# A change to a kernel

A Trainium2 kernel in raw Bass. Each change is traced through the code before it is run; then its result is given, and at the end why.

## The inputs

From the reference program:

~~~python
D_MODEL = 1024
BATCH = 1
SEQ = 2048
DEPTH = 1
HEAD_DIM = 64
MIX_WIDTH = D_MODEL
RWKV_WIDTH = MIX_WIDTH // 2
ATTN_WIDTH = MIX_WIDTH - RWKV_WIDTH
RWKV_HEADS = RWKV_WIDTH // HEAD_DIM
ATTN_Q_HEADS = ATTN_WIDTH // HEAD_DIM
ATTN_KV_HEADS = 2
ATTN_GROUP = ATTN_Q_HEADS // ATTN_KV_HEADS
DECAY_LORA = 64
ICLR_LORA = 64
GATE_LORA = 128
N_DIRS = 2
WINDOW = 128
BLOCK = 128
REL_BUCKETS = 32
REL_MAX_DIST = 128
D_FF = ((8 * D_MODEL // 3 + 127) // 128) * 128
CONV_WIDTH = 3
NORM_EPS = 1e-6
LNX_EPS = 64e-5
RWKV_SPLITS = [RWKV_WIDTH, 2 * RWKV_WIDTH, 3 * RWKV_WIDTH,
               3 * RWKV_WIDTH + DECAY_LORA, 3 * RWKV_WIDTH + DECAY_LORA + ICLR_LORA]
RWKV_COLS = 3 * RWKV_WIDTH + DECAY_LORA + ICLR_LORA + GATE_LORA
KV_COLS = ATTN_KV_HEADS * HEAD_DIM
ATTN_COLS = ATTN_WIDTH + 2 * KV_COLS
N_IN = RWKV_COLS + ATTN_COLS
kernel_name = "hybrid_rwkv7_swa_convglu_encoder"
_drawn_inputs = setup_inputs
def setup_inputs(seed: int = 0) -> dict:
    key = jax.random.key(seed)
    ks = jax.random.split(key, 26)
    L, C = DEPTH, RWKV_WIDTH
    nrm = lambda k, shape, s: jax.random.normal(k, shape, jnp.float32) * s
    return {
        "x": nrm(ks[0], (BATCH, SEQ, D_MODEL), 1.0),
        "g_mix": 1.0 + nrm(ks[1], (L, D_MODEL), 0.02),
        "w_in": nrm(ks[2], (L, D_MODEL, N_IN), D_MODEL ** -0.5),
        "mu_prev": jax.random.uniform(ks[3], (L, RWKV_COLS), jnp.float32, 0.0, 0.5),
        "mu_next": jax.random.uniform(ks[4], (L, RWKV_COLS), jnp.float32, 0.0, 0.5),
        "w0": jax.random.uniform(ks[5], (L, N_DIRS, C), jnp.float32, -6.5, -1.0),
        "w2": nrm(ks[6], (L, N_DIRS, DECAY_LORA, C), 0.1),
        "a0": nrm(ks[7], (L, N_DIRS, C), 0.3),
        "a2": nrm(ks[8], (L, N_DIRS, ICLR_LORA, C), 0.5 * ICLR_LORA ** -0.5),
        "g2": nrm(ks[9], (L, GATE_LORA, C), GATE_LORA ** -0.5),
        "k_k": 0.85 + nrm(ks[10], (L, C), 0.05),
        "k_a": 1.0 + nrm(ks[11], (L, C), 0.05),
        "r_k": nrm(ks[12], (L, RWKV_HEADS, HEAD_DIM), 0.1),
        "lnx_w": 1.0 + nrm(ks[13], (L, C), 0.02),
        "lnx_b": nrm(ks[14], (L, C), 0.01),
        "q_gain": 1.0 + nrm(ks[15], (L, HEAD_DIM), 0.02),
        "k_gain": 1.0 + nrm(ks[16], (L, HEAD_DIM), 0.02),
        "rel_bias": nrm(ks[17], (REL_BUCKETS, ATTN_Q_HEADS), 0.3),
        "sink": nrm(ks[18], (L, ATTN_Q_HEADS), 0.5),
        "w_out": nrm(ks[19], (L, MIX_WIDTH, D_MODEL), MIX_WIDTH ** -0.5),
        "g_ffn": 1.0 + nrm(ks[20], (L, D_MODEL), 0.02),
        "w_up": nrm(ks[21], (L, D_MODEL, 2 * D_FF), D_MODEL ** -0.5),
        "conv_w": nrm(ks[22], (L, CONV_WIDTH, 2 * D_FF), CONV_WIDTH ** -0.5),
        "conv_b": nrm(ks[23], (L, 2 * D_FF), 0.01),
        "w_down": nrm(ks[24], (L, D_FF, D_MODEL), D_FF ** -0.5),
    }
def setup_inputs(seed=0):
    import zlib
    import numpy as np
    out = dict(_drawn_inputs(seed))
    spreads = {}
    factors = {'g_mix': 3.504,
     'w2': 4.276,
     'lnx_w': 28.062,
     'lnx_b': 60.821,
     'q_gain': 8.0,
     'k_gain': 8.0,
     'rel_bias': 7.87,
     'sink': 8.0,
     'g_ffn': 12.647,
     'conv_b': 24.917}
    for name, (base, spread) in spreads.items():
        noise = np.random.default_rng([zlib.crc32(name.encode()), seed]).standard_normal(out[name].shape)
        drawn = base * np.exp(spread * noise) if base else spread * noise
        out[name] = __import__('jax').numpy.asarray(drawn.astype(out[name].dtype))
    for name, factor in factors.items():
        out[name] = (out[name] * factor).astype(out[name].dtype)
    return out
~~~

## The kernel

This version passes the check below. Parts that the changes do not touch are left out, as marked.

~~~python
from contextlib import ExitStack
import numpy as np
import concourse.bass as bass
from concourse import mybir
ALU = mybir.AluOpType
ACT = mybir.ActivationFunctionType
AX_X = mybir.AxisListType.X
F32 = mybir.dt.float32
F32R = mybir.dt.float32r
P = 128
T = 2048
DM = 1024
KD = DM // P
NT = 512
TN = T // NT
# ... lines 16 to 19 left out
AH = 8
L = 64
NCH = T // L
NB = T // P
FT = 22
# ... lines 25 to 31 left out
    at, out = 0, {}
# ... lines 33 to 58 left out
def semaphores(nc, ctx, phase, names):
    return {n: ctx.enter_context(nc.semaphore(f"{phase}_{n}")) for n in names}
# ... lines 61 to 63 left out
def product(pe, out, w_hi, w_lo, x_hi, x_lo, start, stop):
    pe.matmul(out, w_hi, x_hi, start=start, stop=False)
    pe.matmul(out, w_hi, x_lo, start=False, stop=False)
    return pe.matmul(out, w_lo, x_hi, start=False, stop=stop)
def part_product(pe, out, w_hi, w_lo, x_hi, x_lo, start, stop):
    pe.matmul(out, w_hi, x_hi, start=start, stop=False, skip_group_check=True)
    pe.matmul(out, w_hi, x_lo, start=False, stop=False, skip_group_check=True)
    return pe.matmul(out, w_lo, x_hi, start=False, stop=stop, skip_group_check=True)
# ... lines 72 to 79 left out
    half = AH // 2
# ... lines 81 to 84 left out
def first_block(nc, K):
    QK = AH // 2 + 1
    MT = QK + 1
# ... lines 88 to 92 left out
        sb = lambda n, s, t=F32: ctx.enter_context(nc.sbuf_tensor("first_" + n, s, t))
        ps = lambda n, s: ctx.enter_context(nc.psum_tensor("first_" + n, s, F32))
        S = semaphores(nc, ctx, "first", [
            "const_in", "rb_in", "ones_set", "bias_row", "bias_copied", "bias_out", "gained"]
            + [f"x_in{k}" for k in range(KD)] + ["q_saved0", "q_saved1", "q_in", "bias_in"]
            + ["x_squared", "x_summed", "x_rooted", "x_inverted", "scaled", "high", "low",
               "w_in0", "w_in1", "w_hi", "w_lo", "projected", "copied", "squared", "summed", "rooted", "inverted", "normed",
               "turned", "v_copied"])
        xt = sb("xt", [P, KD, NT])
# ... lines 102 to 104 left out
        w_hi = sb("w_hi", [P, 2, KD, P], F32R)
        w_lo = sb("w_lo", [P, 2, KD, P], F32R)
# ... lines 107 to 118 left out
        onehot, outside, row = early[0:32, 0:512], early[0:1, 512:1024], early[0:AH, 1024:1536]
        toks = lambda n: slice(n * NT, (n + 1) * NT)
        is_qk = lambda g: g >= 0 and g % MT < QK
        qk_count = lambda g: g // MT * QK + min(g % MT, QK)
        def done(eng, name, n):
            if n > 0:
                eng.wait_ge(S[name], n)
# ... lines 126 to 235 left out
                def split(g):
                    done(act, f"w_in{g % 2}", 16 * (g // 2 + 1))
                    done(act, "projected", g - 1)
                    nc.scalar.copy(w_hi[:, g % 2], w[:, g % 2]).then_inc(S["w_hi"], 1)
# ... lines 240 to 271 left out
                def body(g, n, m):
                    if g + 1 < ITEMS:
                        split(g + 1)
                    if g >= 1:
                        head_root(g - 1) if is_qk(g - 1) else copy_v(g - 1)
                    if n + 1 < TN:
                        if m in (1, 2):
                            squares(n + 1, range(4 * (m - 1), 4 * m))
                        elif m >= 4:
                            high(n + 1, HIGH[m])
                    take(g)
                    if n + 1 < TN and m == 2:
                        root(n + 1)
# ... lines 285 to 293 left out
                def split(g):
                    done(pool, "w_hi", g + 1)
                    tt(w_lo[:, g % 2], w[:, g % 2], w_hi[:, g % 2].bitcast(F32), ALU.subtract).then_inc(
                        S["w_lo"], 1)
                split(0)
                scale(0, range(KD))
                def body(g, n, m):
                    if g + 1 < ITEMS:
                        split(g + 1)
                    if n + 1 < TN and m >= 3:
                        scale(n + 1, SCALE[m])
# ... lines 305 to 310 left out
                def low(n, ks):
                    for k in ks:
                        done(dve, "high", n * KD + k + 1)
                        nc.vector.scalar_tensor_tensor(
                            out=K.h_lo[:, k, toks(n)], in0=xt[:, k], scalar=K.vec("g_mix", k),
                            in1=K.h_hi[:, k, toks(n)].bitcast(F32), op0=ALU.mult,
                            op1=ALU.subtract).then_inc(S["low"], 1)
# ... lines 318 to 336 left out
                def body(g, n, m):
                    if n + 1 < TN and m == 3:
                        invert(n + 1)
                    if n + 1 < TN and m >= 4:
                        low(n + 1, HIGH[m])
                    if g >= 1 and is_qk(g - 1):
                        normed(g - 1)
# ... lines 344 to 348 left out
def attention_block(nc, K):
    HH = AH // 2
    HW = HH // 2
# ... lines 352 to 357 left out
        sb = lambda n, s: ctx.enter_context(nc.sbuf_tensor("attention_" + n, s, F32))
        ps = lambda n, s: ctx.enter_context(nc.psum_tensor("attention_" + n, s, F32))
        S = semaphores(nc, ctx, "attention", [
            "q_in0", "q_in1", "w_in", "w_hi", "w_lo", "sink_set", "end_sink", "scored", "biased", "exped", "inverted",
            "scaled_pool", "scaled_dve", "turned", "copied_even", "copied_odd", "weighed", "out_copied",
            "out_saved0", "out_saved1"])
# ... lines 364 to 381 left out
        def done(eng, name, n):
            if n > 0:
                eng.wait_ge(S[name], n)
# ... lines 385 to 479 left out
                def copy(i, b, h):
                    if i % 2 == 0:
                        copy_turned(act, nc.scalar.copy, i, b, "copied_even")
# ... lines 483 to 488 left out
                def split(i, b, h):
                    if i == ITEMS - 1:
                        done(act, "w_in", 16)
                        nc.scalar.copy(K.rwkv_hi[:, :, :], K.rwkv_w[:, :, :]).then_inc(S["w_hi"], 1)
# ... lines 493 to 525 left out
                def copy(i, b, h):
                    if i % 2:
                        copy_turned(dve, nc.vector.tensor_copy, i, b, "copied_odd")
# ... lines 529 to 531 left out
                def split(i, b, h):
                    if i == ITEMS - 1:
                        done(dve, "w_hi", 1)
                        nc.vector.tensor_tensor(K.rwkv_lo[:, :, :], K.rwkv_w[:, :, :], K.rwkv_hi[:, :, :].bitcast(F32),
                                                ALU.subtract).then_inc(S["w_lo"], 1)
# ... lines 537 to 541 left out
        sb = lambda n, s, t=F32: ctx.enter_context(nc.sbuf_tensor("rwkv_project_" + n, s, t))
        S = semaphores(nc, ctx, "rwkv_project", ["padded", "keep_a", "keep_set", "w_in", "w_hi", "w_lo"]
                       + [f"{n}{b}" for b in range(2)
                          for n in ("projected", "copied", "mixed0", "mixed1", "mixed2", "stored")]
                       + ["lora_copied", "lora_in", "w0_in"])
        w_hi = [K.rwkv_hi, sb("w_hi1", [P, KD, P], F32R)]
        w_lo = [K.rwkv_lo, sb("w_lo1", [P, KD, P], F32R)]
# ... lines 549 to 556 left out
        store = K.rkv.rearrange("c p m t -> p m c t")
# ... lines 558 to 564 left out
                sp.sem_inc(S["w_in"], 16)
# ... lines 566 to 607 left out
                def split(m, b):
                    act.wait_ge(S["w_in"], m * 16 + 16)
                    nc.scalar.copy(w_hi[b][:, :, :], w[:, :, :]).then_inc(S["w_hi"], 1)
                act.sem_inc(S["w_hi"], 1)
# ... lines 612 to 634 left out
                def split(m, b):
                    dve.wait_ge(S["w_hi"], m + 1)
                    nc.vector.tensor_tensor(w_lo[b][:, :, :], w[:, :, :], w_hi[b][:, :, :].bitcast(F32),
                                            ALU.subtract).then_inc(S["w_lo"], 1)
                dve.sem_inc(S["w_lo"], 1)
# ... lines 640 to 672 left out
GATE = {n: slice(RU * j, RU * j + RU) for j, n in enumerate(GATES)}
# ... lines 674 to 683 left out
        sb = lambda n, s: ctx.enter_context(nc.sbuf_tensor("gates_" + n, s, F32))
        ps = lambda n, s: ctx.enter_context(nc.psum_tensor("gates_" + n, s, F32))
        S = semaphores(nc, ctx, "gates", [
            "tok_lora", "iclr_lora", "ss", "csum", "sig", "iclr", "sq", "log", "inv", "row", "kk", "b1",
            "ones", "less", "csum_out", "keep", "kd", "kn", "w_in", "k_in0", "k_in1", "saved0", "saved1"])
        lora = K.lora
        tri = sb("tri", [P, 2, P])
        row = sb("row", [P, T])
# ... lines 692 to 706 left out
        def done(eng, name, n):
            if n > 0:
                eng.wait_ge(S[name], n)
# ... lines 710 to 848 left out
                    nc.vector.tensor_copy(row[0:64, at], K.xw[0:64, at]).then_inc(S["row"], 1)
# ... lines 850 to 885 left out
def recurrence_block(nc, K):
    LAG = 8
    RING = LAG + 1
    GROUP = 4
    NG = NCH // GROUP
    BL = 32
    PARTS = (0.31, 0.62, 0.93, 1.0)
    SLOTS = range(-LAG - 1, NCH)
# ... lines 894 to 897 left out
        def sb(n, *s):
            return [ctx.enter_context(nc.sbuf_tensor(f"rec_{n}{d}", [P, *s], F32)) for d in range(2)]
        def one(n, *s):
            return ctx.enter_context(nc.sbuf_tensor("rec_" + n, [P, *s], F32))
        S = {}
# ... lines 903 to 921 left out
        toks = sb("toks", RU, 2, L)
# ... lines 923 to 930 left out
        low = sb("low", RU, L)
# ... lines 932 to 940 left out
        bank = [[ctx.enter_context(nc.psum_tensor(f"rec_bank{j}{d}", [P, RU, P], F32)) for j in range(4)]
                for d in range(2)]
# ... lines 943 to 953 left out
        def done(eng, name, d, n):
            if n > 0:
                eng.wait_ge(S[name][d], n)
# ... lines 957 to 1011 left out
                def store(c):
                    for d in DIRS:
                        done(sp, "y_copied", d, c + 1)
                        sp.dma_start(K.y_dirs[d, at_chunk(c, d)],
                                     ys[d][:, c % 2].rearrange("p m t -> p (m t)")).then_inc(
                            S[parity("y", c)][d], 16)
# ... lines 1018 to 1357 left out
def mix_block(nc, K):
    CN = NT // L
    EARLY = 6
    LATE = 2
    SLOTS = TN * KD
    with ExitStack() as ctx:
        sb = lambda n, s, t=F32: ctx.enter_context(nc.sbuf_tensor("mix_" + n, s, t))
        ps = lambda n, s: ctx.enter_context(nc.psum_tensor("mix_" + n, s, F32))
        S = semaphores(nc, ctx, "mix", [
            "g2_in", "w_in0", "w_in1", "w_hi", "w_lo", "y_in", "k_in", "v_in", "a_in", "x_in0", "x_in1", "x_in2",
            "saved0", "saved1", "saved2", "both", "key0", "mean", "centred", "squared", "key1",
            "square_mean", "dot", "gate", "log", "inv", "norm0", "bonus", "with_bonus", "gated", "hi", "lo",
            "used", "summed", "added", "x_squared", "gathered", "total", "total_root", "total_inv",
            "x0_in", "x1_in", "h", "h_hi", "h_lo", "up_w_in", "up_w_hi", "up_w_lo", "ahead"])
        sb("below", [P, K.consts.shape[1]])
        w_hi = sb("w_hi", [P, KD, KD, P], F32R)
        w_lo = sb("w_lo", [P, KD, KD, P], F32R)
        hi = sb("hi", [P, KD, NT], F32R)
        lo = sb("lo", [P, KD, NT], F32R)
        xt = sb("x", [P, 3, NT])
        x_sq = sb("x_sq", [P, 2, NT])
        total = sb("total", [P, NT])
# ... lines 1380 to 1390 left out
        ORDER = list(range(RU, KD)) + list(range(RU))
        slots = range(-EARLY - 1, SLOTS)
        first = lambda n: -EARLY if n == 0 else (n - 1) * KD + LATE
        item_at = {first(n) + u: (n * RU + u, n, u) for n in range(TN) for u in range(RU)}
        toks = lambda n: slice(n * NT, (n + 1) * NT)
# ... lines 1396 to 1405 left out
        def done(eng, name, n):
            if n > 0:
                eng.wait_ge(S[name], n)
# ... lines 1409 to 1413 left out
        with nc.Block() as block:
            @block.sync
            def _(sp):
# ... lines 1417 to 1430 left out
                def load_keys(n, at, rkv, gat):
                    done(sp, "dot", n * RU)
                    for d in range(2):
                        cols = GATE[f"kd_{d}"]
# ... lines 1435 to 1445 left out
                def load_next(n):
                    x2 = K.x2_dram.rearrange("m p t -> p m t")
# ... lines 1448 to 1478 left out
            def _(pe):
# ... lines 1480 to 1525 left out
                def up_ahead(i, to):
                    done(pe, "up_w_lo", i)
                    done(pe, "h_lo", i * HALF)
                    a_hi, a_lo, b_hi, b_lo = up_operand(K, i)
# ... lines 1530 to 1540 left out
            def _(act):
# ... lines 1542 to 1598 left out
            def _(pool):
# ... lines 1600 to 1620 left out
            def _(dve):
# ... lines 1622 to 1626 left out
                def low(n):
                    for i, k in enumerate(ORDER):
                        done(dve, "hi", n * KD + i + 1)
                        if k >= RU:
                            op = tt(lo[:, k], attn[:, k - RU], hi[:, k].bitcast(F32), ALU.subtract)
                        else:
                            op = tt(by_chunk(lo[:, k]), y[:, 0, :, k], by_chunk(hi[:, k].bitcast(F32)),
                                    ALU.subtract)
                        op.then_inc(S["lo"], 1)
# ... lines 1636 to 1700 left out
def up_block(nc, K):
    G = 2 * FT
    HALF = KD // 2
    with ExitStack() as ctx:
        S = semaphores(nc, ctx, "up", [f"p{i}" for i in UP_PARTS] + [f"a_hi{i}" for i in UP_PARTS]
                       + [f"a_lo{i}" for i in UP_PARTS] + [f"b_hi{i}" for i in UP_PARTS]
                       + [f"b_lo{i}" for i in UP_PARTS]
                       + ["a11_in", "a12_in", "a21_in", "a22_in", "s1_sum", "s2_sum", "s3_sum", "s4_sum",
                          "t1_sum", "t2_sum", "t3_sum", "t4_sum", "s1", "u2", "u4", "c11", "c12", "c21", "c22",
                          "tap0_g", "tap1_g", "tap2_g", "tap0_v", "tap1_v", "tap2_v", "sig", "gated", "out",
# ... lines 1711 to 1715 left out
        bank = lambda i: K.up_p[:, i]
# ... lines 1717 to 1719 left out
        count = lambda g: 2 * NT + 1 if second(g) else 2 * NT - 1
        here = lambda g: 1 if second(g) else 2
        cols = lambda g, shift=0: slice(here(g) + shift, here(g) + shift + count(g))
# ... lines 1723 to 1727 left out
        def done(eng, name, n):
            if n > 0:
                eng.wait_ge(S[name], n)
# ... lines 1731 to 1737 left out
        with nc.Block() as block:
            @block.sync
            def _(sp):
# ... lines 1741 to 1754 left out
                def load_second():
                    x2 = K.x2_dram.rearrange("m p t -> p m t")
# ... lines 1757 to 1764 left out
                def store(g):
                    done(sp, "out", g + 1)
                    first = 2 * NT - 1 if second(g) else 0
                    sp.dma_start(K.act_out[g % FT][:, first:first + count(g)], con[:, 1, 0:count(g)]).then_inc(
                        S["saved"], 16)
# ... lines 1770 to 1783 left out
            def _(pe):
                def part(i, g, to, start):
                    n = second(g)
                    done(pe, f"a_lo{i}", g if i <= 2 else g + 1)
                    a_hi, a_lo, b_hi, b_lo = up_operand(K, i)
# ... lines 1789 to 1813 left out
            def _(act):
                copy = nc.scalar.copy
# ... lines 1816 to 1830 left out
                def part_high(i, n):
                    parts_free(act, i, n)
                    for c in range(2):
                        if i in (6, 7):
                            done(act, {6: "t2_sum", 7: "t3_sum"}[i], 2 * n + c + 1)
                            of = K.b_sum[i][:, chunk(c)]
                        elif i in (1, 2):
                            done(act, "h", 16)
                            of = stage[:, 2 * (i - 1), chunk(c)]
                        elif i == 3:
                            done(act, "h", 16 * n)
                            of = stage[:, 3, chunk(c)]
                        elif i == 5:
                            done(act, "t1_sum", 2 * n + c + 1)
                            of = stage[:, 1, chunk(c)]
                        else:
                            done(act, "t4_sum", 2 * n + c + 1)
                            of = stage[:, 0, chunk(c)]
                        copy(K.b_hi[i][:, chunk(c)], of).then_inc(S[f"b_hi{i}"], 1)
                def s1(g):
                    done(act, "p1", g)
                    done(act, "c11", g)
                    copy(s1_sb[:, :], bank(UP_X[g % 2])).then_inc(S["s1"], 1)
                def u2(g):
                    done(act, "p6", g + 1)
                    done(act, "c21", g)
                    copy(u2_sb[:, :], bank(UP_X[g % 2])).then_inc(S["u2"], 1)
                def u4(g):
                    done(act, "p5", g + 1)
                    done(act, "c22", g)
                    copy(u4_sb[:, :], bank(UP_X[g % 2])).then_inc(S["u4"], 1)
                def c12(g):
                    done(act, "p3", g + 1)
                    done(act, "gated", g)
                    done(act, "kept", g)
                    copy(raw[:, 0, T1], bank(UP_X[g % 2])).then_inc(S["c12"], 1)
                def tap0(half, g):
# ... lines 1868 to 1878 left out
                    nc.scalar.activation(con[:, half, 0:count(g)], raw[:, half, cols(g)], ACT.Identity,
                                         scale=cw(1, half, g), bias=cb(half, g)).then_inc(S[f"tap0_{c}"], 1)
                def sigmoid(g):
                    done(act, "tap2_g", g + 1)
                    done(act, "kept", g + 1)
                    nc.scalar.activation(raw[:, 0, cols(g)], con[:, 0, 0:count(g)], ACT.Sigmoid).then_inc(S["sig"], 1)
# ... lines 1885 to 1928 left out
            def _(pool):
                nc.gpsimd.memset(raw[:, :, 1:2 + 2 * NT + 1:2 * NT + 1], 0.0).then_inc(S["padded"], 1)
                for g in range(G):
                    if second(g):
                        done(pool, "gated", g)
                        done(pool, "tap2_v", g)
                        nc.gpsimd.tensor_copy(raw[:, :, 0:2], halo[:, g % FT]).then_inc(S["kept"], 1)
                    else:
                        done(pool, "c12", g + 1)
                        done(pool, "c22", g + 1)
                        nc.gpsimd.tensor_copy(halo[:, g % FT], raw[:, :, 2 * NT:2 * NT + 2]).then_inc(S["kept"], 1)
            @block.vector
            def _(dve):
                tt = nc.vector.tensor_tensor
                stt = nc.vector.scalar_tensor_tensor
                add, sub = ALU.add, ALU.subtract
                def s3_sum(g):
# ... lines 1946 to 1948 left out
                    tt(K.a_sum[7][:, :, :], A["11"], A["21"], sub).then_inc(S["s3_sum"], 1)
                def s2_sum(g):
# ... lines 1951 to 1953 left out
                    tt(K.a_sum[6][:, :, :], A["22"], K.a_sum[7][:, :, :], sub).then_inc(S["s2_sum"], 1)
                def s4_sum(g):
                    done(dve, "a_lo2", g)
                    done(dve, "s2_sum", g + 1)
                    tt(A["12"], A["12"], K.a_sum[6][:, :, :], sub).then_inc(S["s4_sum"], 1)
                def s1_sum(g):
                    done(dve, "p5", g)
                    tt(K.a_sum[5][:, :, :], A["21"], A["22"], add).then_inc(S["s1_sum"], 1)
                def low(i, g, of):
                    done(dve, f"a_hi{i}", g if i <= 2 else g + 1)
                    if i == 6:
                        done(dve, "s4_sum", g + 1)
                    if i == 7:
                        done(dve, "s2_sum", g + 1)
                    tt(K.a_lo[i][:, :, :], of, f32(K.a_hi[i][:, :, :]), sub).then_inc(S[f"a_lo{i}"], 1)
                def summed_low(i, g):
                    low(i, g, K.a_sum[i][:, :, :])
                def t3_sum(n, c):
                    parts_free(dve, 7, n)
                    done(dve, "h", 16 * n)
                    tt(K.b_sum[7][:, chunk(c)], stage[:, 3, chunk(c)], stage[:, 1, chunk(c)], sub).then_inc(
                        S["t3_sum"], 1)
                def t2_sum(n, c):
                    parts_free(dve, 6, n)
                    done(dve, "t3_sum", 2 * n + c + 1)
                    tt(K.b_sum[6][:, chunk(c)], K.b_sum[7][:, chunk(c)], stage[:, 0, chunk(c)], add).then_inc(
                        S["t2_sum"], 1)
                def t1_sum(n, c):
                    tt(stage[:, 1, chunk(c)], stage[:, 1, chunk(c)], stage[:, 0, chunk(c)], sub).then_inc(
                        S["t1_sum"], 1)
                def t4_sum(n, c):
                    done(dve, "t2_sum", 2 * n + c + 1)
                    done(dve, "t1_sum", 2 * n + c + 1)
                    done(dve, "b_lo1", 2 * n)
                    tt(stage[:, 0, chunk(c)], stage[:, 2, chunk(c)], K.b_sum[6][:, chunk(c)], sub).then_inc(
                        S["t4_sum"], 1)
                def part_low(i, n, c):
# ... lines 1991 to 1995 left out
                    of = (K.b_sum[i][:, chunk(c)] if i >= 6 else
                          stage[:, {1: 0, 2: 2, 3: 3, 4: 0, 5: 1}[i], chunk(c)])
                    tt(K.b_lo[i][:, chunk(c)], of, f32(K.b_hi[i][:, chunk(c)]), sub).then_inc(S[f"b_lo{i}"], 1)
# ... lines 1999 to 2005 left out
                def c11(g):
                    done(dve, "p2", g)
                    done(dve, "s1", g + 1)
                    done(dve, "gated", g)
                    tt(raw[:, 0, T0], bank(UP_Z), s1_sb[:, :], add).then_inc(S["c11"], 1)
                def c22(g):
                    done(dve, "p7", g + 1)
                    done(dve, "u4", g + 1)
                    done(dve, "kept", g)
                    tt(raw[:, 1, T1], bank(UP_Y[g % 2]), u4_sb[:, :], add).then_inc(S["c22"], 1)
                def c21(g):
                    done(dve, "p4", g + 1)
                    done(dve, "u2", g + 1)
                    tt(raw[:, 1, T0], bank(UP_Y[g % 2]), u2_sb[:, :], add).then_inc(S["c21"], 1)
                def taps(half, g):
                    c = "gv"[half]
                    to = con[:, half, 0:count(g)]
                    done(dve, f"tap0_{c}", g + 1)
                    stt(out=to, in0=raw[:, half, cols(g, -1)], scalar=cw(0, half, g), in1=to, op0=ALU.mult,
                        op1=ALU.add).then_inc(S[f"tap1_{c}"], 1)
                    done(dve, f"tap1_{c}", g + 1)
                    stt(out=to, in0=raw[:, half, cols(g, 1)], scalar=cw(2, half, g), in1=to, op0=ALU.mult,
                        op1=ALU.add).then_inc(S[f"tap2_{c}"], 1)
                def gated(g):
                    done(dve, "sig", g + 1)
                    to = con[:, 0, 0:count(g)]
                    tt(to, to, raw[:, 0, cols(g)], ALU.mult).then_inc(S["gated"], 1)
                def out(g):
                    done(dve, "gated", g + 1)
                    done(dve, "tap2_v", g + 1)
                    tt(con[:, 1, 0:count(g)], con[:, 0, 0:count(g)], con[:, 1, 0:count(g)], ALU.mult).then_inc(
# ... lines 2037 to 2043 left out
                def second_parts(n):
                    for c in range(2):
                        t1_sum(n, c)
                        t4_sum(n, c)
                        part_low(6, n, c)
                for g in range(-1, G + 1):
                    switch = g == LAST
                    now, ahead = live(g), live(g + 1)
                    if live(g - 1):
                        c21(g - 1)
                    if now:
                        low(4, g, A["22"])
# ... lines 2056 to 2058 left out
                    if ahead:
                        s3_sum(g + 1)
                    if live(g - 1):
                        taps(1, g - 1)
                    if ahead:
                        s2_sum(g + 1)
# ... lines 2065 to 2067 left out
                    if now:
                        c11(g)
# ... lines 2070 to 2073 left out
                    if ahead and g >= 0:
                        low(2, g + 1, A["12"])
                    if now:
                        c22(g)
                    if ahead:
                        s4_sum(g + 1)
                        summed_low(6, g + 1)
                        s1_sum(g + 1)
                        summed_low(5, g + 1)
                    if g == -1 or switch:
                        second_parts(second(g + 1))
                    if switch:
                        for c in range(2):
                            part_low(2, 1, c)
                    if g == -1 or switch:
                        for c in range(2):
                            part_low(5, second(g + 1), c)
                    if live(g + 2):
                        low(1, g + 2, A["11"])
                    if 3 <= g < 3 + 2 * KD:
                        scaled(g - 3)
                    if now:
                        taps(0, g)
                    if ahead:
                        low(3, g + 1, A["12"])
                    if g == -1 or switch:
                        for i in (3, 4):
                            for c in range(2):
# ... lines 2102 to 2214 stand in the diff
            conv_w=3 * 2 * FT, conv_b=2 * FT)
def build(nc, d, out):
    K = Kit()
    K.nc = nc
    K.d = d
    K.out = out
    cat, ncst = columns_at(CONST_COLS)
    vat, nvec = columns_at(VECS)
    K.vec_at = vat
    K.bias_rows = nc.dram_tensor("bias_rows", [AH, BIAS_COPIES, 512], F32, kind=d["_scratch"]).ap()
    K.rkv = nc.dram_tensor("rkv_chunks", [NCH, P, 3 * RU, L], F32, kind=d["_scratch"]).ap()
    K.gates = nc.dram_tensor("gate_chunks", [NCH, P, len(GATES) * RU, L], F32, kind=d["_scratch"]).ap()
    K.q_dram = nc.dram_tensor("q_dram", [P, AH // 2, T], F32, kind=d["_scratch"]).ap()
    K.v_chunks = nc.dram_tensor("v_chunks", [NCH, P, RU * L], F32, kind=d["_scratch"]).ap()
    K.attn_out = nc.dram_tensor("attn_out", [P, RU, T], F32, kind=d["_scratch"]).ap()
    K.y_dirs = nc.dram_tensor("y_dirs", [2, NCH, P, RU * L], F32, kind=d["_scratch"]).ap()
    K.x2_dram = nc.dram_tensor("x2_dram", [KD, P, T], F32, kind=d["_scratch"]).ap()
    K.act_out = nc.dram_tensor("act_out", [FT, P, T], F32, kind=d["_scratch"]).ap()
    with ExitStack() as ctx:
        K.early = ExitStack()
        K.vecs = ctx.enter_context(nc.sbuf_tensor("vecs_sb", [P, nvec], F32))
        K.consts = K.early.enter_context(nc.sbuf_tensor("consts_sb", [P, ncst], F32))
        K.const = lambda n: K.consts[:, cat[n][0]:cat[n][1]]
        K.vec = lambda n, i=None: (K.vecs[:, vat[n][0]:vat[n][1]] if i is None
                                   else K.vecs[:, vat[n][0] + i:vat[n][0] + i + 1])
        phases(nc, K)
def phases(nc, K):
# ... lines 2242 to 2244 left out
    right.enter_context(hold("edge", [P, L // 8], F32, "right"))
    with hold("h_hi", wide, F32R) as K.h_hi, hold("h_lo", wide, F32R) as K.h_lo:
# ... lines 2247 to 2255 left out
        K.xg = gate.enter_context(hold("xg", [P, T], F32, "right"))
        K.xw = small.enter_context(hold("xw", [P, T], F32, "right"))
        K.lora = small.enter_context(hold("lora", [P, 4, RW], F32, "right"))
# ... lines 2259 to 2261 left out
    K.rv = shared.enter_context(hold("rv", [P, 2, T // TN // L, RU, L], F32, "right"))
    K.inp = shared.enter_context(hold("rec_inp", [P, 2, 2, 5 * RU, L], F32, "right"))
# ... lines 2264 to 2266 left out
    K.a_hi, K.a_lo, K.b_hi, K.b_lo = {}, {}, {}, {}
    K.a_sum, K.b_sum = {}, {}
    def hold_a(stack, i, side="left"):
        K.a_hi[i] = stack.enter_context(hold(f"up_a_hi{i}", part, F32R, side))
        with hold(f"up_a_sum{i}", part, F32, side) as K.a_sum[i]:
            pass
        K.a_lo[i] = stack.enter_context(hold(f"up_a_lo{i}", part, F32R, side))
    def hold_b(stack, i, side="left"):
        K.b_hi[i] = stack.enter_context(hold(f"up_b_hi{i}", [P, KD // 2, NT], F32R, side))
        with hold(f"up_b_sum{i}", [P, KD // 2, NT], F32, side) as K.b_sum[i]:
            pass
        K.b_lo[i] = stack.enter_context(hold(f"up_b_lo{i}", [P, KD // 2, NT], F32R, side))
    K.stage = right.enter_context(hold("up_stage", [P, 4, KD // 2, NT], F32, "right"))
# ... lines 2280 to 2284 left out
    with ExitStack() as up:
# ... lines 2286 to 2295 left out
        K.up_p = up.enter_context(nc.psum_tensor("up_p", [P, 8, NT], F32))
# ... lines 2297 to 2300 left out
def kernel(**inputs):
# ... lines 2302 to 2316 left out
    w_in = g["w_in"][0]
# ... lines 2318 to 2334 left out
    laid = dict(
# ... lines 2336 to 2343 left out
        w_down=g["w_down"][0].reshape(FT, 128, DM))
# ... lines 2345 to 2354 left out
~~~

## The check

Each version is built for the chip and then run in the instruction-level simulator with its race detector on. The run must end, and the outputs must be finite and agree with the reference within bounds. A version can fail by a data race, a semaphore race, a deadlock, NaN or inf, wrong values, a read of memory that it has not written, or a refusal by the build. The simulator fills memory that was never written with NaN and refuses most reads of bytes that still belong to an earlier tile. The race detector takes semaphore waits and drains, with what follows from them, as order. Queue order serves between TensorE's matmuls and transposes, except in the row-tile case below; on another engine it does not order a compute instruction's write after an earlier compute instruction's read, whatever the distance. It also counts as data races, when nothing orders them, two engines on one PSUM bank and 32-partition quadrant, reads included; two matmuls from different row tiles of one tiling mode into one bank and quadrant; and two Pool instructions in which different Q7 cores both read or both write the same 16 partitions, the cores being counted from each operand's start partition. A wait on an engine's compute instruction covers its earlier compute instructions. Most reads of SBUF or PSUM bytes last written under another tensor's name are refused, padding included.

## Change 1, to the kernel above

~~~diff
--- before.py
+++ after.py
@@ -2102,113 +2102,235 @@
                                 part_low(i, second(g + 1), c)
         end_phase(nc, S)
 def down_block(nc, K):
-    SLOTS = FT // 2
+    HK = FT // 2
+    HM = KD // 2
+    ORDER = (1, 2, 7, 6, 5, 3, 4)
+    PASS = len(ORDER) * HK
+    STEPS = 2 * PASS
+    KEEP = 4
+    RING = HK - KEEP
     with ExitStack() as ctx:
         sb = lambda n, s, t=F32: ctx.enter_context(nc.sbuf_tensor("down_" + n, s, t))
-        S = semaphores(nc, ctx, "down", [f"w_in{k}" for k in range(FT)] + [f"act_in{k}" for k in range(SLOTS)]
-                       + ["x_in", "w_hi", "w_lo", "act_hi", "act_lo", "summed", "added", "saved"])
-        w = sb("w", [P, FT, DM])
-        w_hi = sb("w_hi", [P, 2, DM], F32R)
-        w_lo = sb("w_lo", [P, 2, DM], F32R)
-        at = sb("act", [P, SLOTS, NT])
-        at_hi = sb("act_hi", [P, 2, NT], F32R)
-        at_lo = sb("act_lo", [P, 2, NT], F32R)
-        xt = sb("x2", [P, KD, NT])
-        total = sb("total", [P, KD, NT])
-        p_d = ctx.enter_context(nc.psum_tensor("down_p", [P, KD, NT], F32))
-        act_dram = K.act_out.rearrange("j p t -> p j t")
+        S = semaphores(nc, ctx, "down", [f"in{i}_{k}" for i in (1, 2, 7, 6) for k in range(HK)]
+                       + ["a_hi", "a_lo", "b_hi", "b_lo", "s3_sum", "t3_sum", "s2_sum", "t2_sum", "s1_sum", "t1_sum",
+                          "s4_sum", "t4_sum", "summed", "s1", "u2", "u4", "c11", "c12", "c21", "c22",
+                          "xa_in", "xb_in", "saved_a", "saved_b"])
+        a = {i: sb(f"a{i}", [P, HK, NT]) for i in ("11", "12", "21", "22")}
+        b = {i: sb(f"b{i}", [P, HK, NT]) for i in ("11", "12", "21", "22")}
+        a_hi, a_lo = (sb(n, [P, 2, NT], F32R) for n in ("a_hi", "a_lo"))
+        b_hi, b_lo = (sb(n, [P, 2, NT], F32R) for n in ("b_hi", "b_lo"))
+        one = sb("one", [P, HM, NT])
+        two = b["12"]
+        p_x, p_y = (ctx.enter_context(nc.psum_tensor("down_p_" + n, [P, HM, NT], F32)) for n in "xy")
+        act_dram = K.act_out
         x2_dram = K.x2_dram.rearrange("m p t -> p m t")
-        out_dram = K.out.rearrange("m p t -> p m t")
-        def quarters(eng, body):
-            with eng.Fori(0, TN - 1) as n:
-                body(n, False)
-            body(TN - 1, True)
+        step = lambda n, i, k: n * PASS + ORDER.index(i) * HK + k
+        steps = [(s, s // PASS, ORDER[s % PASS // HK], s % HK) for s in range(STEPS)]
+        ring = lambda k: KEEP + k % RING
+        a_of = {1: "11", 2: "12", 7: "11", 6: "11", 5: "21", 3: "12", 4: "22"}
+        b_of = {1: "11", 2: "21", 7: "12", 6: "11", 5: "12", 3: "22", 4: "21"}
+        def toks(n, half):
+            return slice((2 * n + half) * NT, (2 * n + half + 1) * NT)
+        def a_operand(i, k):
+            return a[a_of[i]][:, k]
+        def b_operand(i, k):
+            return b[b_of[i]][:, ring(k) if i == 5 else k]
+        def done(eng, name, n):
+            if n > 0:
+                eng.wait_ge(S[name], n)
         with nc.Block() as block:
             @block.sync
             def _(sp):
-                sp.sem_inc(S["saved"], 16)
-                def load_act(first, k):
-                    sp.dma_start(at[:, k % SLOTS], act_dram[:, k, bass.ds(first, NT)]).then_inc(
-                        S[f"act_in{k % SLOTS}"], 16)
-                for k in range(SLOTS):
-                    sp.dma_start(w[:, k], K.d["w_down"][k]).then_inc(S[f"w_in{k}"], 16)
-                    load_act(0, k)
-                for k in range(SLOTS, FT):
-                    sp.dma_start(w[:, k], K.d["w_down"][k]).then_inc(S[f"w_in{k}"], 16)
-                sp.dma_start(xt[:, :, :], x2_dram[:, :, 0:NT]).then_inc(S["x_in"], 16)
-                def body(n, last):
-                    now = n * NT
-                    after = now + NT
-                    for k in range(SLOTS, FT):
-                        sp.wait_ge(S["act_lo"], n * FT + k - SLOTS + 1)
-                        load_act(now, k)
-                    if not last:
-                        for k in range(SLOTS):
-                            sp.wait_ge(S["act_lo"], n * FT + k + SLOTS + 1)
-                            load_act(after, k)
-                    for m in range(KD):
-                        sp.wait_ge(S["added"], n * KD + m + 1 + KD)
-                        sp.dma_start(out_dram[:, m, bass.ds(now, NT)], total[:, m]).then_inc(
-                            S["saved"], 16)
-                    if not last:
-                        sp.dma_start(xt[:, :, :], x2_dram[:, :, bass.ds(after, NT)]).then_inc(
-                            S["x_in"], 16)
-                for n in range(TN):
-                    body(n, n == TN - 1)
-                sp.wait_ge(S["saved"], 16 + 16 * TN * KD)
+                def load_a(i, name, k):
+                    row, col = int(name[1]) - 1, int(name[0]) - 1
+                    sp.dma_start(a[name][:, k], K.d["w_down"][row * HK + k][:, col * NT:(col + 1) * NT]).then_inc(
+                        S[f"in{i}_{k}"], 16)
+                def load_b(i, name, n, k):
+                    row, half = int(name[0]) - 1, int(name[1]) - 1
+                    sp.dma_start(b[name][:, k], act_dram[row * HK + k][:, toks(n, half)]).then_inc(
+                        S[f"in{i}_{k}"], 16)
+                def load_one(n, col, half):
+                    sp.dma_start(one[:, :, :], x2_dram[:, col * HM:(col + 1) * HM, toks(n, half)]).then_inc(
+                        S["xa_in"], 16)
+                def load_two(n):
+                    done(sp, "b_lo", step(n, 7, KEEP - 1) + 1)
+                    sp.dma_start(two[:, 0:KEEP], x2_dram[:, HM:2 * HM, toks(n, 0)]).then_inc(S["xb_in"], 16)
+                def store(name, n, col, half, of, saved):
+                    for m in range(HM):
+                        done(sp, name, HM * n + m + 1)
+                        sp.dma_start(K.out[col * HM + m][:, toks(n, half)], of[:, m]).then_inc(S[saved], 16)
+                def one_saved(count):
+                    sp.wait_ge(S["saved_a"], 16 * HM * count)
+                for k in range(HK):
+                    load_a(1, "11", k)
+                    load_b(1, "11", 0, k)
+                load_one(0, 0, 0)
+                for k in range(HK):
+                    load_a(2, "12", k)
+                    load_b(2, "21", 0, k)
+                    load_b(7, "22", 0, k)
+                    load_b(7, "12", 0, k)
+                    load_a(7, "21", k)
+                for k in range(HK):
+                    load_a(6, "22", k)
+                for n in range(2):
+                    more = n == 0
+                    store("c11", n, 0, 0, one, "saved_a")
+                    load_two(n)
+                    one_saved(3 * n + 1)
+                    load_one(n, 1, 1)
+                    if more:
+                        for k in range(HK):
+                            done(sp, "a_lo", step(n, 5, k) + 1)
+                            load_a(7, "21", k)
+                            done(sp, "s4_sum", n * HK + k + 1)
+                            load_a(1, "11", k)
+                    store("c22", n, 1, 1, one, "saved_a")
+                    one_saved(3 * n + 2)
+                    load_one(n, 0, 1)
+                    if more:
+                        for k in range(HK):
+                            done(sp, "t4_sum", n * HK + k + 1)
+                            load_b(1, "11", n + 1, k)
+                            done(sp, "b_lo", step(n, 3, k) + 1)
+                            load_a(2, "12", k)
+                            load_b(7, "22", n + 1, k)
+                    store("c12", n, 0, 1, one, "saved_a")
+                    if more:
+                        one_saved(3 * n + 3)
+                        load_one(n + 1, 0, 0)
+                        for k in range(HK):
+                            done(sp, "b_lo", step(n, 4, k) + 1)
+                            load_b(2, "21", n + 1, k)
+                            load_a(6, "22", k)
+                            if k >= KEEP:
+                                load_b(7, "12", n + 1, k)
+                    store("c21", n, 1, 0, two, "saved_b")
+                    sp.wait_ge(S["saved_b"], 16 * HM * (n + 1))
+                    if more:
+                        for k in range(KEEP):
+                            load_b(7, "12", n + 1, k)
+                one_saved(6)
             @block.tensor
             def _(pe):
-                def body(n, last):
-                    for k in range(FT):
-                        b = k % 2
-                        pe.wait_ge(S["w_lo"], n * FT + k + 1)
-                        pe.wait_ge(S["act_lo"], n * FT + k + 1)
-                        for m in range(KD):
-                            if k == 0:
-                                pe.wait_ge(S["added"], n * KD + m + 1)
-                            cols = slice(m * P, (m + 1) * P)
-                            product(pe, p_d[:, m], w_hi[:, b, cols], w_lo[:, b, cols], at_hi[:, b],
-                                    at_lo[:, b], k == 0, k == FT - 1).then_inc(S["summed"], 1)
-                quarters(pe, body)
+                for s, n, i, k in steps:
+                    pe.wait_ge(S["a_lo"], s + 1)
+                    pe.wait_ge(S["b_lo"], s + 1)
+                    to = p_y if i in (2, 7, 4) else p_x
+                    for m in range(HM):
+                        if k == 0:
+                            if i in (1, 2):
+                                done(pe, "c12" if i == 1 else "c21", HM * (n - 1) + m + 1 if n else 0)
+                            else:
+                                name = {7: "c11", 6: "s1", 5: "u2", 3: "u4", 4: "c22"}[i]
+                                done(pe, name, HM * n + m + 1)
+                        cols = slice(m * P, (m + 1) * P)
+                        part_product(pe, to[:, m], a_hi[:, s % 2, cols], a_lo[:, s % 2, cols], b_hi[:, s % 2],
+                                     b_lo[:, s % 2], i in (1, 2, 7) and k == 0, k == HK - 1).then_inc(S["summed"], 1)
             @block.scalar
             def _(act):
-                act.sem_inc(S["summed"], 2 * KD)
-                def split(n, k):
-                    act.wait_ge(S["summed"], (n * FT + k + 1) * KD)
-                    act.wait_ge(S[f"w_in{k}"], 16)
-                    nc.scalar.copy(w_hi[:, k % 2], w[:, k]).then_inc(S["w_hi"], 1)
-                    act.wait_ge(S[f"act_in{k % SLOTS}"], n * 32 + 16 * (k // SLOTS) + 16)
-                    nc.scalar.copy(at_hi[:, k % 2], at[:, k % SLOTS]).then_inc(S["act_hi"], 1)
-                def body(n, last):
-                    for k in range(1, FT):
-                        split(n, k)
-                    if not last:
-                        split(n + 1, 0)
-                split(0, 0)
-                quarters(act, body)
+                for s, n, i, k in steps:
+                    done(act, "summed", HM * (s - 1))
+                    if i in (1, 2):
+                        done(act, f"in{i}_{k}", 32 * (n + 1))
+                    elif i == 4:
+                        done(act, f"in6_{k}", 16 * (n + 1))
+                    else:
+                        name = {7: "s3_sum", 6: "s2_sum", 5: "s1_sum", 3: "s4_sum"}[i]
+                        done(act, name, n * HK + k + 1)
+                    nc.scalar.copy(a_hi[:, s % 2], a_operand(i, k)).then_inc(S["a_hi"], 1)
+                    if i == 3:
+                        done(act, f"in7_{k}", 48 * (n + 1))
+                    elif i not in (1, 2):
+                        name = {7: "t3_sum", 6: "t2_sum", 5: "t1_sum", 4: "t4_sum"}[i]
+                        done(act, name, n * HK + k + 1)
+                    nc.scalar.copy(b_hi[:, s % 2], b_operand(i, k)).then_inc(S["b_hi"], 1)
             @block.vector
             def _(dve):
-                dve.sem_inc(S["added"], KD)
-                def split(n, k):
-                    dve.wait_ge(S["w_hi"], n * FT + k + 1)
-                    nc.vector.tensor_tensor(w_lo[:, k % 2], w[:, k], w_hi[:, k % 2].bitcast(F32),
-                                            ALU.subtract).then_inc(S["w_lo"], 1)
-                    dve.wait_ge(S["act_hi"], n * FT + k + 1)
-                    nc.vector.tensor_tensor(at_lo[:, k % 2], at[:, k % SLOTS], at_hi[:, k % 2].bitcast(F32),
-                                            ALU.subtract).then_inc(S["act_lo"], 1)
-                def body(n, last):
-                    for k in range(1, FT):
-                        split(n, k)
-                    if not last:
-                        split(n + 1, 0)
-                    dve.wait_ge(S["x_in"], n * 16 + 16)
-                    dve.wait_ge(S["saved"], n * 16 * KD + 16)
-                    for m in range(KD):
-                        dve.wait_ge(S["summed"], (n * FT + FT - 1) * KD + m + 1 + 2 * KD)
-                        nc.vector.tensor_tensor(total[:, m], p_d[:, m], xt[:, m], ALU.add).then_inc(
-                            S["added"], 1)
-                split(0, 0)
-                quarters(dve, body)
+                tt = nc.vector.tensor_tensor
+                add, sub = ALU.add, ALU.subtract
+                def low(s, i, k):
+                    done(dve, "a_hi", s + 1)
+                    tt(a_lo[:, s % 2], a_operand(i, k), a_hi[:, s % 2].bitcast(F32), sub).then_inc(S["a_lo"], 1)
+                    done(dve, "b_hi", s + 1)
+                    tt(b_lo[:, s % 2], b_operand(i, k), b_hi[:, s % 2].bitcast(F32), sub).then_inc(S["b_lo"], 1)
+                def sums3(n, k):
+                    done(dve, f"in7_{k}", 48 * (n + 1))
+                    tt(a["11"][:, k], a["11"][:, k], a["21"][:, k], sub).then_inc(S["s3_sum"], 1)
+                    tt(b["12"][:, k], b["22"][:, k], b["12"][:, k], sub).then_inc(S["t3_sum"], 1)
+                def sums2(n, k):
+                    done(dve, f"in6_{k}", 16 * (n + 1))
+                    tt(a["11"][:, k], a["22"][:, k], a["11"][:, k], sub).then_inc(S["s2_sum"], 1)
+                    tt(b["11"][:, k], b["12"][:, k], b["11"][:, k], add).then_inc(S["t2_sum"], 1)
+                def s1_sum(k):
+                    tt(a["21"][:, k], a["21"][:, k], a["22"][:, k], add).then_inc(S["s1_sum"], 1)
+                def t1_sum(k):
+                    tt(b["12"][:, ring(k)], b["22"][:, k], b["11"][:, k], sub).then_inc(S["t1_sum"], 1)
+                def s4_sum(k):
+                    tt(a["12"][:, k], a["12"][:, k], a["11"][:, k], sub).then_inc(S["s4_sum"], 1)
+                def t4_sum(k):
+                    tt(b["21"][:, k], b["21"][:, k], b["11"][:, k], sub).then_inc(S["t4_sum"], 1)
+                def after(name, n, m, at_step, to, bank, before=None):
+                    done(dve, "summed", HM * at_step + m + 1)
+                    if before:
+                        done(dve, before, HM * n + m + 1)
+                    tt(to[:, m], bank[:, m], to[:, m], add).then_inc(S[name], 1)
+                def s1(n):
+                    done(dve, "xa_in", 16 * (3 * n + 1))
+                    for m in range(HM):
+                        after("s1", n, m, step(n, 1, HK - 1), one, p_x)
+                def c11(n):
+                    for m in range(HM):
+                        after("c11", n, m, step(n, 2, HK - 1), one, p_y, "s1")
+                def u2(n):
+                    done(dve, "xb_in", 16 * (n + 1))
+                    for m in range(HM):
+                        after("u2", n, m, step(n, 6, HK - 1), two, p_x)
+                def u4(n):
+                    done(dve, "xa_in", 16 * (3 * n + 2))
+                    for m in range(HM):
+                        after("u4", n, m, step(n, 5, HK - 1), one, p_x)
+                def c22(n, m):
+                    after("c22", n, m, step(n, 7, HK - 1), one, p_y, "u4")
+                def c12(n):
+                    done(dve, "xa_in", 16 * (3 * n + 3))
+                    for m in range(HM):
+                        after("c12", n, m, step(n, 3, HK - 1), one, p_x)
+                def c21(n):
+                    for m in range(HM):
+                        after("c21", n, m, step(n, 4, HK - 1), two, p_y, "u2")
+                for s, n, i, k in steps:
+                    low(s, i, k)
+                    if k == 0:
+                        if i == 1 and n > 0:
+                            c21(n - 1)
+                        if i == 2:
+                            s1(n)
+                        if i == 7:
+                            c11(n)
+                        if i == 5:
+                            u2(n)
+                        if i == 3:
+                            u4(n)
+                        if i == 4:
+                            c12(n)
+                    if i == 2:
+                        sums3(n, k)
+                    if i == 7:
+                        sums2(n, k)
+                    if i == 6:
+                        s1_sum(k)
+                        if k >= HK - RING + 1:
+                            t1_sum(k - (HK - RING + 1))
+                    if i == 5:
+                        if k + RING - 1 < HK:
+                            t1_sum(k + RING - 1)
+                        s4_sum(k)
+                    if i == 3:
+                        t4_sum(k)
+                        if 1 <= k <= HM:
+                            c22(n, k - 1)
+                c21(1)
         end_phase(nc, S)
 VECS = dict(eps=1, g_mix=KD, g_ffn=KD, mu_prev=R_TILES, mu_next=R_TILES, q_gain=1, k_gain=1, k_k=RU, k_a=RU,
             r_k=RU, lnx_w=RU, lnx_b=RU, w0=2 * RU, a0=2 * RU, sink=AH, tiny=1, ln_eps=1,
~~~

### Trace

1. Hunks, in order.
 - Constants and allocations: `HK`=11, `HM`=4, `PASS`=77, `STEPS`=154, `KEEP`=4, `RING`=7. Four `a` and four `b` tiles of [P, 11, 512]; `a_hi/a_lo/b_hi/b_lo` of two slots; `one`; `two = b["12"]`; PSUM `p_x`, `p_y` of four banks each; about 70 semaphores.
 - Sync queue: loads per quadrant tile, reloads for pass n=1, residual loads into `one` and `b["12"][0:4]`, stores.
 - Tensor: 154 steps of four `part_product` calls, with `start` only for i in (1, 2, 7) at k=0.
 - Scalar: high parts. Vector: low parts, in-place sums, PSUM folds.

2. Does it fit? `a` and `b` take 2 × 4 × 22528 = 180224 bytes, the split slots 4 × 4096 = 16384, and `one` 8192: 204800 in all. Against about 208 KiB, about 8,000 bytes remain. The listed vectors come to roughly 270 words, about 1.1 KB. What else is held at this point is in lines left out. The old block filled eight PSUM banks too, and `p_x` plus `p_y` fill eight. No refusal follows from this.

3. Is the algebra right? `load_a` takes row from `name[1]` and column from `name[0]`, so `a["12"]` is output half 1, contraction half 2.
 - `sums3`: a11 = A11−A21 = S3, b12 = B22−B12 = T3.
 - `sums2`: a11 = A22−S3 = S2, b11 = T3+B11 = T2.
 - `s1_sum`: A21+A22. `t1_sum`: B22−T2 = B12−B11. `s4_sum`: A12−S2. `t4_sum`: B21−T2, the negated T4.
 - `p_x` gathers P1, P1+P6, then +P5, then +P3 = C12. `p_y` holds P2, is restarted with P7, then takes −P4.
 - `one` becomes x+P1+P2 = C11; later x+U4+P7 = C22; `two` becomes x+U2+P7−P4 = C21.
 The values are correct if the order holds.

4. Do the PSUM folds race with matmuls? Entering i=7, each bank m waits for `c11`; entering 6, for `s1`; 5, for `u2`; 3, for `u4`; 4, for `c22`; pass 1 waits for `c12` and `c21`. Each `after` waits for `summed` at HM·step+m+1. One product fills one bank, so `start` clears only its own bank, as the Trainium skill's PSUM page describes the 2 KiB zero region. Adding P6 onto P1 uses bits still set. These lines close it.

5. Split slots: at step s Scalar waits `done(act, "summed", HM * (s - 1))`, so steps through s−2 are finished on the Tensor engine, which had waited for `a_lo` and `b_lo` of those steps. After `done(dve, "a_hi", s + 1)`, Vector is therefore ordered behind its own `b_lo` of step s−2 and what precedes it. It is not ordered behind its own work of step s−1, nor behind its current `low`. Slot reuse at distance two is safe.

6. Semaphore counts: `in1_k` receives 2 DMAs a pass (wait 32), `in2_k` 2 (32), `in7_k` 3 (48), `in6_k` 1 (16); pass 1 doubles each. `xa_in` reaches 16, 32, 48, 64, 80, 96 against waits 16·(3n+1..3). `saved_a` gets 64 per store group; the last wait, 384, matches six groups. Reloads that add to a sem come behind a Vector step that already saw the first total. The counts agree.

7. Deadlock? Sync passes `c11` (issued at step 7, k=0), loads `two`, then `one`; `u2` at step 5, k=0 needs `two`, `u4` at step 3, k=0 needs the second `one`. The third `one` follows `c22`, issued at step 3, k=1..4, before `c12` at step 4. `c21(0)` sits after `low` of the first pass-1 step, whose loads were issued before `store("c12", ...)`. T3 slots 0..3 of pass 1 load after `saved_b`, and are first wanted at step 2, k=0. No cycle appears.

8. In-place sums on Vector: is each old operand read complete?
 - `sums3(0,0)` at step 11 overwrites a11[0], read by `low` at step 0. Step 5's cover reaches step 9: closed. The same distance serves k=5 and k=10.
 - `sums2(0,0)` at step 22 overwrites a11[0] with S2. Immediately before, `low(22, 7, 0)` executes `tt(a_lo[:, s % 2], a_operand(i, k), ...)` with `a_operand` = a11[0]. Between them come only `done(dve, "b_hi", s + 1)`, the `b_lo` op, the `c11` folds (k=0) and `done(dve, f"in6_{k}", 16 * (n + 1))`. Scalar's `b_hi` of step 22 waits for `t3_sum` and for `summed` 84, i.e. through step 20. `c11` waits for `summed` up to 88, i.e. step 21, and for `s1`. `in6` comes from a DMA with no wait at n=0. None of them follows `a_lo` of step 22. The check gives Vector queue order no force for a write after an earlier read, whatever the distance. So the write to a11[k] is unordered with the `a_lo` read of a11[k], for all 11 values of k and both passes.

9. The surviving `up_block` waits explicitly for such own-engine reads: `done(dve, "a_lo2", g)` before `s4_sum` overwrites `A["12"]`. No counterpart exists in `sums2`.

10. The ring: at step 5, k=1, `t1_sum(7)` writes b12 slot 4+7%7 = 4, which `low` of step 5, k=0 read one step earlier. The cover from step 5 above stops two steps back, so this is open as well. `t1_sum(6)` writes slot 10, last read in i=7, and is closed.

11. The `two` overlay: `load_two` waits `done(sp, "b_lo", step(n, 7, KEEP - 1) + 1)`, step 25 for n=0, count 26. But `sums2(0,3)` is issued after that `low` and reads b12[3] in `tt(b["11"][:, k], b["12"][:, k], ...)`. The DMA into b12[0:4] is therefore unordered with that read: a second, cross-engine hazard.

12. Other reloads: a21 waits for `a_lo` of step 5, a11 for `s4_sum`, b11 for `t4_sum`, a12 and b22 for `b_lo` of step 3, b21, a22 and b12 tail for `b_lo` of step 4; each follows the last reader.

13. Weighing: values, counts and progress hold. The `sums2` overwrite of a11[k] beside its own `low` read is unordered on every schedule and is met first, at step 22; the `load_two` and ring hazards come later. The forecast is a data race.

Verdict before the run: it fails with a data race (chance of passing: 4 in 100).

### Result

The version failed with a data race.

~~~text
RaceCondition: Single-core race (core 0)
WRITE(down_b12) without proper synchronization with prior op READ(down_b12) which is DVE instruction #2609, but this WRITE is only synchronized with DVE instructions through #2607. The current op is SDMA packets on HWDGE queue of SP (qSPDynamicHW) engines 0,1,2,3,4,5,6,7,8,9,10,11,12,13,14,15 (#1005 on engine 0).
Prior Instruction I-37129 : DVE TensorTensor out=[dt.float32@down_b11_set+1536:[[5632, 128], [1, 512]]] in=[dt.float32@down_b12_set+1536:[[5632, 128], [1, 512]], dt.float32@down_b11_set+1536:[[5632, 128], [1, 512]]] op=AluOpType.add  update:S[down_t2_sum]++1
Current Instruction I-33811 :  SP DMACopy wait:S[down_b_lo]>=26 out=[dt.float32@down_b12_set:[[5632, 128], [512, 4], [1, 512]]] in=[dt.float32@x2_dram_set+1048576:[[2048, 128], [262144, 4], [1, 512]]] queue=qSPDynamicHW mode=Copy oob_is_err=True cce_op=AluOpType.bypass single_packet=False ant_dge_precooked=True  update:S[down_xb_in]+=16
~~~

## Trying a fix

Step 11 found this: `down_b_lo` >= 26 covers Vector only through #2607, while the racing read, #2609, is `sums2(0, 3)` incrementing `t2_sum`. `load_two` must wait for that count. The waits missing in steps 8 and 10 are supplied too.

~~~diff
--- before.py
+++ after.py
@@ -2154,5 +2154,5 @@
                         S["xa_in"], 16)
                 def load_two(n):
-                    done(sp, "b_lo", step(n, 7, KEEP - 1) + 1)
+                    done(sp, "t2_sum", n * HK + KEEP)
                     sp.dma_start(two[:, 0:KEEP], x2_dram[:, HM:2 * HM, toks(n, 0)]).then_inc(S["xb_in"], 16)
                 def store(name, n, col, half, of, saved):
@@ -2261,4 +2261,5 @@
                 def sums2(n, k):
                     done(dve, f"in6_{k}", 16 * (n + 1))
+                    done(dve, "a_lo", step(n, 7, k) + 1)
                     tt(a["11"][:, k], a["22"][:, k], a["11"][:, k], sub).then_inc(S["s2_sum"], 1)
                     tt(b["11"][:, k], b["12"][:, k], b["11"][:, k], add).then_inc(S["t2_sum"], 1)
@@ -2325,4 +2326,5 @@
                     if i == 5:
                         if k + RING - 1 < HK:
+                            done(dve, "b_lo", s)
                             t1_sum(k + RING - 1)
                         s4_sum(k)
~~~

The `t2_sum` wait, 4 then 15, follows every read of b12[0:4] by `low` and `sums2`. The two Vector waits order the a11 overwrite and the ring reuse behind their readers. All three counts come from work already issued or independent of the residual load, so no cycle appears, and no space is added. What remains is a hidden fault in left-out lines or the rounding of the seven-product scheme; both look less likely than a pass. Chance of passing: 86 in 100.

The patched version passed the check.

The run confirms that the three waits together pass; the patched version was not run on a chip. The `t2_sum` wait cures the reported race. The two Vector waits were tested only together with it, so neither is proven necessary. With them `sums2` follows the `a_lo` write of its own step. The seven products, the ring and the overlay stay. No other printed place needs mending.

## Why change 1 failed

The deciding rule is the check's: a wait on an engine's compute instruction covers that instruction and its earlier compute instructions, never the later ones. Before the change `xt` had no second use: its reload came behind stores that waited for `added`, the increment of the add that reads it last.

A chip could be harmed too. The Trainium skill's DMA page says that the DMA engines do not wait on semaphores; any wait is made by the issuing sequencer before dispatch. `sums2` may be held on `in6_3` while the residual DMA lands, and T2 would then take residual values.

The trace in hindsight. The outcome was reached with the wrong fault ranked first; step 11 held the reported one, with the right numbers.

Step 13 is false where it says that the `sums2` overwrite "is met first, at step 22", with the `load_two` hazard later. The reported prior read is the second sum of `sums2(0, 3)`, so four in-place writes of a11 had gone before it in Vector's queue, at steps 22 to 25, without a report. No printed wait of the failing version orders those writes after `low`'s read, as step 8 said; why the checker let them pass is not shown.

Step 10's ring hazard was not reported in the failing run, which stopped earlier, at the residual load. The patched version closes it together with step 8's. Step 2's total is of printed allocations; that they fit beside what else is held rests on left-out lines and on the build, which did not refuse.

To carry over. When a DMA reuses a buffer's bytes, find the last instruction on each engine that reads them and check that the DMA waits for it, or for something ordered after it. The count of an earlier reader in the same loop trip is not enough.
